# A change to a kernel

A Trainium2 kernel in raw Bass. Each change is traced through the code before it is run; then its result is given, and at the end why.

## The inputs

From the reference program:

~~~python
D_MODEL = 1024
BATCH = 1
SEQ = 256
DEPTH = 1
CHUNK = 64
N_MEM = 256
EPS = 1e-6
ROPE_THETA = 10000.0
RET_HEADS = 4
RET_DK = 64
RET_DV = 128
SWA_HEADS = 4
SWA_KV_HEADS = 2
SWA_DH = 64
SWA_WINDOW = 128
SWA_WIN_CHUNKS = SWA_WINDOW // CHUNK
MEM_HEADS = 4
MEM_DH = 64
N_EXPERTS = 32
TOP_K = 4
D_EXPERT = D_MODEL
SWIGLU_LIMIT = 7.0
SWIGLU_ALPHA = 1.702
MOE_BLOCK = 256
RET_QK_W = RET_HEADS * RET_DK
RET_V_W = RET_HEADS * RET_DV
SWA_Q_W = SWA_HEADS * SWA_DH
SWA_KV_W = SWA_KV_HEADS * SWA_DH
MEM_Q_W = MEM_HEADS * MEM_DH
MEM_KV_W = 2 * MEM_HEADS * MEM_DH
MIX_WIDTH = RET_V_W + SWA_Q_W + MEM_Q_W
IN_SPLITS = (RET_QK_W, RET_QK_W, RET_V_W, RET_V_W, SWA_Q_W, SWA_KV_W, SWA_KV_W, MEM_Q_W)
IN_WIDTH = RET_QK_W * 2 + RET_V_W * 2 + SWA_Q_W + SWA_KV_W * 2 + MEM_Q_W
kernel_name = "hybrid_retention_swa_memory_moe_block"
_drawn_inputs = setup_inputs
def setup_inputs(seed: int = 0) -> dict:
    key = jax.random.key(seed)
    ks = jax.random.split(key, 24)
    f32 = jnp.float32
    nrm = lambda k, shape, s: jax.random.normal(k, shape, f32) * s
    gain = lambda k, shape: 1.0 + 0.02 * jax.random.normal(k, shape, f32)
    x = jax.random.normal(ks[0], (BATCH, SEQ, D_MODEL), f32)
    mem = jax.random.normal(ks[1], (BATCH, N_MEM, D_MODEL), f32)
    offsets = jax.random.randint(ks[2], (BATCH, 1), 0, 64, dtype=jnp.int32) * CHUNK
    positions = (offsets + jnp.arange(SEQ, dtype=jnp.int32)[None, :]).astype(jnp.int32)
    return {
        "x": x,
        "mem": mem,
        "positions": positions,
        "g_mix": gain(ks[3], (DEPTH, D_MODEL)),
        "g_mem": gain(ks[4], (DEPTH, D_MODEL)),
        "w_in": nrm(ks[5], (DEPTH, D_MODEL, IN_WIDTH), D_MODEL ** -0.5),
        "w_mem_kv": nrm(ks[6], (DEPTH, D_MODEL, MEM_KV_W), D_MODEL ** -0.5),
        "swa_q_gain": gain(ks[7], (DEPTH, SWA_DH)),
        "swa_k_gain": gain(ks[8], (DEPTH, SWA_DH)),
        "swa_sinks": nrm(ks[9], (DEPTH, SWA_HEADS), 0.5),
        "mem_q_gain": gain(ks[10], (DEPTH, MEM_DH)),
        "mem_k_gain": gain(ks[11], (DEPTH, MEM_DH)),
        "w_out": nrm(ks[12], (DEPTH, MIX_WIDTH, D_MODEL), MIX_WIDTH ** -0.5),
        "g_ffn": gain(ks[13], (DEPTH, D_MODEL)),
        "w_router": nrm(ks[14], (DEPTH, D_MODEL, N_EXPERTS), D_MODEL ** -0.5),
        "b_router": nrm(ks[15], (DEPTH, N_EXPERTS), 0.01),
        "w_up": nrm(ks[16], (DEPTH, N_EXPERTS, D_MODEL, 2 * D_EXPERT), D_MODEL ** -0.5),
        "b_up": nrm(ks[17], (DEPTH, N_EXPERTS, 2 * D_EXPERT), 0.01),
        "w_down": nrm(ks[18], (DEPTH, N_EXPERTS, D_EXPERT, D_MODEL), D_EXPERT ** -0.5),
        "b_down": nrm(ks[19], (DEPTH, N_EXPERTS, D_MODEL), 0.01),
    }
def setup_inputs(seed=0):
    import zlib
    import numpy as np
    out = dict(_drawn_inputs(seed))
    spreads = {}
    factors = {'g_mem': 7.977,
     'swa_q_gain': 19.191,
     'swa_k_gain': 27.685,
     'swa_sinks': 8.0,
     'mem_q_gain': 6.196,
     'mem_k_gain': 5.577,
     'b_up': 36.727,
     'b_down': 42.49,
     'g_ffn': 4.505,
     'b_router': 7.242}
    for name, (base, spread) in spreads.items():
        noise = np.random.default_rng([zlib.crc32(name.encode()), seed]).standard_normal(out[name].shape)
        drawn = base * np.exp(spread * noise) if base else spread * noise
        out[name] = __import__('jax').numpy.asarray(drawn.astype(out[name].dtype))
    for name, factor in factors.items():
        out[name] = (out[name] * factor).astype(out[name].dtype)
    return out
~~~

## The kernel

This version passes the check below. Parts that the changes do not touch are left out, as marked.

~~~python
from contextlib import ExitStack
import numpy as np
import concourse.bass as bass
from concourse import mybir
P = 128
CHUNK = 64
EPS = 1e-6
ROPE_THETA = 10000.0
RET_HEADS, RET_DV = 4, 128
SWA_HEADS, SWA_KV_HEADS = 4, 2
MEM_HEADS = 4
DH = 64
TOP_K = 4
LIMIT = 7.0
ALPHA = 1.702
SCALE = DH ** -0.5
MASKED = -1e30
FAR = 1e9
SLOTS = 64
RING = 8
SLOT_COLS = 4096
F32 = mybir.dt.float32
I32 = mybir.dt.int32
U32 = mybir.dt.uint32
ALU = mybir.AluOpType
ACT = mybir.ActivationFunctionType
AX_X = mybir.AxisListType.X
TWO_PI_HI = 6.28125
TWO_PI_MID = float(np.float32(np.round((2 * np.pi - TWO_PI_HI) * 2.0 ** 20) / 2.0 ** 20))
TWO_PI_LO = float(np.float32(2 * np.pi - TWO_PI_HI - TWO_PI_MID))
ROUND = 12582912.0
PI = float(np.float32(np.pi)) - 2.0 ** -22
CONST_WIDTHS = {"ident": P, "inv": DH // 2, "band": 6, "iota": SLOTS, "before": P, "half": 2, "row": 18, "dist": 3 * P}
CONST_FIRST = P + DH // 2
CONST_AT = {}
CONST_COLS = 0
# ... lines 37 to 39 left out
DIST_AT = CONST_AT["dist"][0]
ROW_WIDTHS = {"swa_q": DH, "swa_k": DH, "mem_q": DH, "mem_k": DH, "sinks": SWA_HEADS, "b_router": 32}
ROW_AT = {}
ROW_COLS = 0
# ... lines 44 to 46 left out
def shape_constants(n_experts):
    c = np.zeros((P, CONST_COLS), np.float32)
    def put(name, a):
        lo, hi = CONST_AT[name]
        c[:a.shape[0], lo:hi] = a
# ... lines 52 to 54 left out
    for key0, frame0, frames in ((0, 0, 2 * P), (P, P, P)):
        m, n = key0 + p[:, None], frame0 + np.arange(frames)[None, :]
        dist.append(np.where(m // CHUNK <= n // CHUNK, np.abs(n - m), FAR))
    put("dist", np.concatenate(dist, 1))
    for frame0, keys in ((0, P), (P, 2 * P)):
        n, m = frame0 + p[:, None], np.arange(0, keys, CHUNK)[None, :]
        ahead = n // CHUNK - m // CHUNK
        band.append(np.where((ahead >= 0) & (ahead <= 1), 0.0, MASKED))
# ... lines 63 to 65 left out
    put("iota", np.broadcast_to(np.arange(SLOTS), (P, SLOTS)))
    put("before", p[:, None] < p[None, :])
    put("half", np.broadcast_to(np.arange(2), (P, 2)))
    pair = np.arange(18) % (n_experts // 2)
    put("row", p[:, None] % n_experts - 2.0 * pair[None, :])
    return c
def layer_kernel(nc, x, mem, positions, norm_gains, w_in, w_mem_kv, small_params, w_out, w_router, w_up, b_up,
                 w_down, b_down, constants, out):
    _, S, D = x.shape
    E = w_router.shape[2]
    F = w_down.shape[2]
    TILES = S // P
    KD = D // P
    KF = F // P
    PAIRS = E // 2
    BLOCKS = S // SLOTS
    N = 512
    MQ_BANKS = RV_BANKS = RET_O_BANKS = (2, 7)
    MEMT_BANKS = MIXED_BANKS = (0, 1, 3, 4)
    HEAD_BANKS = (5, 6, 0, 1)
    RET_BANKS = (3, 2, 7, 4)
    H2_BANKS = (2, 7, 5, 6)
    ROUTE_BANKS = (2, 5)
    LAST_BANKS = (0, 1, 2, 3)
    assert (S, D, F, E) == (256, 1024, 1024, P // 4) and mem.shape[1] == S
    MIX_CHUNKS = 8
    UP_CHUNKS = KD
    DOWN_CHUNKS = KF // 2
    PAIR_CHUNKS = UP_CHUNKS + DOWN_CHUNKS
    assert 2 * PAIR_CHUNKS % RING == 0 and PAIRS % 2 == 0
    LAPS = 2 * PAIR_CHUNKS // RING
    MIX_SLOTS = RING - 2
    OUTSIDE_UP, OUTSIDE_DOWN = 0, UP_CHUNKS
    HALF_OUTSIDE = UP_CHUNKS + 2
    FIRST_UP = 1
    BASE = MIX_CHUNKS - 2
    MIX_LOADS = (2, 2, 1, 1, 1, 1, 0, 0)
    with ExitStack() as ctx:
        def sb(name, shape, dt=F32):
            return ctx.enter_context(nc.sbuf_tensor(name, shape, dt))
        def sem(name):
            return ctx.enter_context(nc.semaphore(name))
        psum = ctx.enter_context(nc.psum_tensor("psum", [P, 8, N], F32))
        ring = sb("ring", [P, MIX_SLOTS, SLOT_COLS])
        xy = sb("xy", [P, TILES, D])
        const = sb("const", [P, DIST_AT])
        ones = sb("ones", [P, P])
        norm_gain = sb("norm_gain", [P, 3 * KD])
        param = sb("param", [P, ROW_COLS])
        wr = sb("wr", [P, KD, E])
        small = sb("small", [P, 224])
        pos_i = sb("pos_i", [P, TILES], I32)
        top_i = sb("top_i", [P, TILES, 8], U32)
        count_i = sb("count_i", [1, 1], I32)
        KIB = 256
        WORK_KIB = 88
        work = sb("work", [P, WORK_KIB * KIB])
        at = [0]
        def carve(cols):
            at[0] += cols
            assert at[0] <= WORK_KIB * KIB
            return work[:, at[0] - cols:at[0]]
        xn = carve(8 * KIB).rearrange("p (t d) -> p t d", t=TILES)
        late_start = at[0]
        hT = carve(8 * KIB).rearrange("p (k n) -> p k n", k=KD)
# ... lines 131 to 153 left out
        turns = start_cols[:, 512:512 + 2 * TILES * (DH // 2)].rearrange("p (a t n) -> p a t n", a=2, t=TILES)
        retP = xn.rearrange("p t d -> p (t d)")[:, 0:1536].rearrange("p (h n) -> p h n", h=RET_HEADS)
        rope_r = xn.rearrange("p t d -> p (t d)")[:, 0:1024].rearrange("p (t n) -> p t n", t=TILES)
        rkT = xn.rearrange("p t d -> p (t d)")[:, 1536:2048].rearrange("p (g n) -> p g n", g=2)
        rqT = mq.rearrange("p t n -> p (t n)").rearrange("p (g n) -> p g n", g=2)
        skT = tmpB[:, 768:1024]
# ... lines 160 to 165 left out
        XT = carve(4 * KIB).rearrange("p (k s) -> p k s", k=KD)
        act_start = at[0]
        actT = carve(4 * KIB).rearrange("p (k s) -> p k s", k=KF)
        sig = carve(4 * KIB)
        sel = carve(1 * KIB).rearrange("p (t s) -> p t s", t=TILES)
        gated = carve(1 * KIB).rearrange("p (t s) -> p t s", t=TILES)
        place = carve(TILES * (BLOCKS * E + 2)).rearrange("p (t c) -> p t c", t=TILES)
        assert at[0] <= cat_end
        at[0] = cat_end
        Y = carve(4 * KIB)
# ... lines 176 to 178 left out
        gates = carve(TILES * E).rearrange("p (t e) -> p t e", t=TILES)
        assert at[0] <= extra_start
        at[0] = extra_start
        slots = [ring[:, s, :] for s in range(MIX_SLOTS)] + [carve(SLOT_COLS), carve(SLOT_COLS)]
        outside_down = carve(SLOT_COLS)
        outside_up = [work[:, start:start + 2 * F] for start in (late_start, act_start)]
# ... lines 185 to 190 left out
        def cols(n):
            used[0] += n
            assert used[0] <= small.shape[1]
            return small[:, used[0] - n:used[0]]
        ss_mem, rs_mem = cols(TILES), cols(TILES)
# ... lines 196 to 213 left out
        def table(shape):
            n = int(np.prod(shape))
            at[0] += n
            assert at[0] <= 2 * F
            names = "abc"[:len(shape)]
            return tables[:, at[0] - n:at[0]].rearrange(f"p ({' '.join(names)}) -> p {' '.join(names)}",
                                                        **dict(zip(names, shape)))
# ... lines 221 to 225 left out
        def constant(name, rows=P):
            lo, hi = CONST_AT[name]
            return const[0:rows, lo:hi]
        def parameter(name):
            lo, hi = ROW_AT[name]
            return param[:, lo:hi]
# ... lines 232 to 241 left out
        slot_used = sem("slot_used")
# ... lines 243 to 251 left out
        mkv_done, mv_ready, mk_ready = sem("mkv_done"), sem("mv_ready"), sem("mk_ready")
        mq_done, mq_ready = sem("mq_done"), sem("mq_ready")
        swa_done, swa_qk_ready, sv_ready = sem("swa_done"), sem("swa_qk_ready"), sem("sv_ready")
        rqk_done, rqk_ready = sem("rqk_done"), sem("rqk_ready")
        rv_done, rv_ready = sem("rv_done"), sem("rv_ready")
        rg_done, rg_sig, rg_ready = sem("rg_done"), sem("rg_sig"), sem("rg_ready")
        turnedA, turnsA_ready = sem("turnedA"), sem("turnsA_ready")
        turnedB, turnsB_ready = sem("turnedB"), sem("turnsB_ready")
        mem_scored, mem_max_ready, mem_exp, memP_ready = (
            sem("mem_scored"), sem("mem_max_ready"), sem("mem_exp"), sem("memP_ready"))
        swa_scored, swa_max_ready, swa_exp, swaP_ready = (
            sem("swa_scored"), sem("swa_max_ready"), sem("swa_exp"), sem("swaP_ready"))
        ret_scored, retP_ready = sem("ret_scored"), sem("retP_ready")
        memP_turned, memPT_ready = sem("memP_turned"), sem("memPT_ready")
        swaP_turned, swaPT_ready = sem("swaP_turned"), sem("swaPT_ready")
        mem_read, swa_read, ret_read = sem("mem_read"), sem("swa_read"), sem("ret_read")
        cat_mem, cat_swa, ret_gated, ret_turned, cat_ret = (
            sem("cat_mem"), sem("cat_swa"), sem("ret_gated"), sem("ret_turned"), sem("cat_ret"))
        mixed, x2_ready, xn2_ready = sem("mixed"), sem("x2_ready"), sem("xn2_ready")
        h2_turned, h2T_ready, routed, top_ready, top_exp = (
            sem("h2_turned"), sem("h2T_ready"), sem("routed"), sem("top_ready"), sem("top_exp"))
        chosen_ready, gates_ready, placed, count_ready = (
            sem("chosen_ready"), sem("gates_ready"), sem("placed"), sem("count_ready"))
        gates_turned, counted = sem("gates_turned"), sem("counted")
        block_gathered, block_ready = sem("block_gathered"), sem("block_ready")
        sel_ready, gated_ready, whose_ready = sem("sel_ready"), sem("gated_ready"), sem("whose_ready")
        biased, gathered, xt_ready = sem("biased"), sem("gathered"), sem("xt_ready")
        glu_ready, lin1_ready, sig_ready, act_ready = sem("glu_ready"), sem("lin1_ready"), sem("sig_ready"), sem("act_ready")
        up_done = sem("up_done")
        up_read = sem("up_read")
        gated_turned, back_ready = sem("gated_turned"), sem("back_ready")
        act_turned, actT_ready = sem("act_turned"), sem("actT_ready")
        down_half, y_ready, combined, y_added = sem("down_half"), sem("y_ready"), sem("combined"), sem("y_added")
        w_mem_sb = ring[:, 0, :].rearrange("p (k n) -> p k n", k=KD)
        w_mq_sb = ring[:, 2, 0:2048].rearrange("p (k n) -> p k n", k=KD)
        mem_sb = ring[:, 2, 2048:4096].rearrange("p (t d) -> p t d", t=TILES)
        GROUP_SLOTS = (3, 4, 5, 1)
        w_group_sb = [ring[:, s, :].rearrange("p (k n) -> p k n", k=KD) for s in GROUP_SLOTS]
        w_out_sb = [ring[:, n, :].rearrange("p (k n) -> p k n", k=KD) for n in range(2)]
        def in_ring(u, j, first=False):
            g = BASE + u * PAIR_CHUNKS + j + (first and j < UP_CHUNKS)
            return (g + 2) % RING, g // RING - 1
        def chunk_landed(eng, h, u, j, first=False):
            s, lap = in_ring(u, j, first)
            eng.wait_ge(landed[s], h * (16 * LAPS) + 16 * (MIX_LOADS[s] + lap + 1))
            return slots[s]
        def chunks_used(q, j):
            return q * PAIR_CHUNKS + (BASE + j)
        block = ctx.enter_context(nc.Block())
        def overflowing(eng):
            eng.wait_ge(count_ready, 1)
            return eng.value_load(count_i[0:1, 0:1], min_val=0, max_val=S) > SLOTS
        def further_blocks(eng, pair):
            with eng.Fori(1, BLOCKS) as b:
                with eng.Fori(0, PAIRS) as p:
                    pair(b * PAIRS + p, p)
        def further_twos(eng, pair):
            with eng.Fori(1, BLOCKS) as b:
                with eng.Fori(0, PAIRS // 2) as h:
                    for u in range(2):
                        pair(b * (PAIRS // 2) + h, h, u)
        @block.sync
        def _(sp):
            sp.dma_start(const[:, 0:CONST_FIRST], constants[:, 0:CONST_FIRST]).then_inc(const_in, 16)
            for t in range(TILES):
# ... lines 317 to 331 left out
            def load(s, p, j):
                if j < UP_CHUNKS:
                    src = w_up[0, bass.ds(2 * p, 2), j * P:(j + 1) * P, :].rearrange("e r n -> r e n")
                    sp.dma_start(slots[s].rearrange("r (e n) -> r e n", e=2), src).then_inc(landed[s], 16)
                    return
                i = j - UP_CHUNKS
                src = w_down[0, bass.ds(2 * p, 2), 2 * i * P:(2 * i + 2) * P, :]
                if i < DOWN_CHUNKS - 1:
                    sp.dma_start(slots[s].rearrange("r (e n) -> r e n", e=2), src.rearrange("e (r k) n -> r e (k n)", k=2)
                                 ).then_inc(landed[s], 16)
                    return
                src = src.rearrange("e (r k) n -> r e k n", k=2)
                dst = slots[s].rearrange("r (e k n) -> r e k n", e=2, k=2)
                for k, done in ((0, last_half_in), (1, landed[s])):
                    sp.dma_start(dst[:, :, k], src[:, :, k]).then_inc(done, 16)
            def pair(h, expert_h, u):
                for j in range(PAIR_CHUNKS):
                    sp.wait_ge(slot_used, h * (2 * PAIR_CHUNKS) + (BASE + u * PAIR_CHUNKS + j - RING + 1))
                    load(in_ring(u, j)[0], expert_h * 2 + u, j)
            def down_half_source(e):
                i = HALF_OUTSIDE - UP_CHUNKS
                return w_down[0, e, 2 * i * P:(2 * i + 2) * P, :].rearrange("(r k) n -> r (k n)", k=2)
            def first_pair():
                ring_chunks = [j for j in range(PAIR_CHUNKS) if j not in (OUTSIDE_UP, OUTSIDE_DOWN)]
                for c, j in enumerate(ring_chunks):
                    s, _ = in_ring(0, j, True)
                    if c < 4:
                        sp.wait_ge(slot_used, c + 3)
                    elif c < 6:
                        sp.wait_ge(ret_turned, TILES)
                    else:
                        sp.wait_ge(slot_used, c + 1)
                    if j == HALF_OUTSIDE:
                        sp.dma_start(slots[s][:, 2 * F:], down_half_source(1)).then_inc(landed[s], 16)
                    else:
                        load(s, 0, j)
                    if c == 5:
                        sp.dma_start(outside_half, down_half_source(0)).then_inc(outside_half_in, 16)
                        i = OUTSIDE_DOWN - UP_CHUNKS
                        sp.dma_start(outside_down.rearrange("r (e n) -> r e n", e=2),
                                     w_down[0, 0:2, 2 * i * P:(2 * i + 2) * P, :].rearrange("e (r k) n -> r e (k n)", k=2)
                                     ).then_inc(outside_down_in, 16)
                    elif c == 7:
                        sp.wait_ge(slot_used, MIX_CHUNKS)
                        sp.wait_ge(routed, TILES)
                        for e in range(2):
                            sp.dma_start(outside_up[e], w_up[0, e, OUTSIDE_UP * P:(OUTSIDE_UP + 1) * P, :]
                                         ).then_inc(outside_up_in, 16)
            def store_result(q_end):
                for n in range(2):
                    for t in range(TILES):
                        sp.wait_ge(y_added, 4 * q_end + 2 * n + t + 1)
                        sp.dma_start(out[0, t * P:(t + 1) * P, n * N:(n + 1) * N], xy[:, t, n * N:(n + 1) * N]
                                     ).then_inc(out_written, 16)
# ... lines 386 to 399 left out
            def step(ins):
                count[0] += 1
                ins.then_inc(pool_step, 1)
                pool.wait_ge(pool_step, count[0])
            nc.gpsimd.memset(ones[:], 1.0).then_inc(ones_ready, 1)
            step(nc.gpsimd.memset(minus_half, -0.5))
            def root(name, summed, done, ss, rs, width):
                n = ss.shape[1]
                pool.wait_ge(summed, done)
                step(nc.gpsimd.tensor_scalar(ss, ss, 1.0 / width, EPS, ALU.mult, ALU.add))
                nc.gpsimd.tensor_tensor(rs, ss, minus_half[:, 0:n], ALU.pow).then_inc(rstd[name], 1)
# ... lines 411 to 420 left out
        def _(act):
# ... lines 422 to 424 left out
            def row_squares(name, src, ss, arrived, other):
                for t in range(TILES):
                    act.wait_ge(arrived[t], 16)
                    if t > 0:
                        act.wait_ge(squares[name], t)
                    nc.scalar.activation(other, src[:, t], ACT.Square, accum_out=ss[:, t:t + 1]
                                         ).then_inc(squares[name], 1)
# ... lines 432 to 434 left out
            for k in range(KD):
                if k % 2 == 0:
                    act.wait_ge(mem_turned, k // 2 + 1)
                nc.scalar.activation(memT[:, k], psum[:, MEMT_BANKS[k // 2], (k % 2) * 256:(k % 2 + 1) * 256], ACT.Copy,
                                     scale=norm_gain[:, KD + k:KD + k + 1]).then_inc(memT_ready, 1)
            act.wait_ge(rstd["x"], 1)
            act.wait_ge(squares["mem"], TILES)
# ... lines 442 to 474 left out
            def gate_sigmoid(t):
                act.wait_ge(rg_done, t + 1)
                nc.scalar.activation(rg[:, t], psum[:, 3 + t], ACT.Sigmoid, scale=rs_x[:, t:t + 1]).then_inc(rg_sig, 1)
# ... lines 478 to 524 left out
            for t in range(TILES):
# ... lines 526 to 528 left out
                act.wait_ge(rstd["ffn"], t + 1)
                nc.scalar.activation(xn[:, t], xy[:, t], ACT.Copy, scale=rs_ffn[:, t:t + 1]).then_inc(xn2_ready, 1)
                act.wait_ge(top_ready, t + 1)
                nc.scalar.activation(top_g[:, t], top_v[:, t, 0:TOP_K], ACT.Exp, bias=top_neg[:, t:t + 1],
# ... lines 533 to 536 left out
            def pair(q, p):
# ... lines 538 to 548 left out
                for n in range(2):
                    if n == 0:
                        act.wait_ge(down_half, q + 1)
                    else:
                        act.wait_ge(slot_used, chunks_used(q, PAIR_CHUNKS))
                    nc.scalar.activation(Y[:, n * N:(n + 1) * N], psum[:, 4 + n], ACT.Copy).then_inc(y_ready, 1)
            with act.Fori(0, PAIRS) as q:
# ... lines 556 to 559 left out
        def _(dve):
            V = nc.vector
            count = [0]
            def step(ins):
                count[0] += 1
                ins.then_inc(dve_step, 1)
                dve.wait_ge(dve_step, count[0])
            dve.wait_ge(params_spread, 2)
            V.tensor_copy(norm_gain[:], psum[:, 7, 0:3 * KD]).then_inc(params_ready, 1)
            V.tensor_copy(param[:], psum[:, 7, 64:64 + ROW_COLS]).then_inc(params_ready, 1)
            def turned_gain(dst, src, gain0, k0, kn, n):
                g = norm_gain[:, gain0 + k0:gain0 + k0 + kn].unsqueeze(2).to_broadcast([P, kn, n])
                return V.tensor_tensor(dst, src.rearrange("p (k n) -> p k n", k=kn), g, ALU.mult)
            dve.wait_ge(params_ready, 2)
            for i in range(4):
                dve.wait_ge(x_turned, i + 1)
                turned_gain(hT[:, 2 * i:2 * i + 2], psum[:, 3 + i], 0, 2 * i, 2, 256).then_inc(hT_ready, 1)
            dve.wait_ge(pos_in, 16)
            step(V.tensor_copy(posf, pos_i[:]))
# ... lines 579 to 598 left out
            for t in range(TILES):
                V.tensor_scalar(cosr[:, t], cos2[:, t], rs_x[:, t:t + 1], None, ALU.mult)
                last = V.tensor_scalar(sinr[:, t], sin2[:, t], rs_x[:, t:t + 1], None, ALU.mult)
            last.then_inc(rotation_ready, 1)
            def heads(a, n):
                return a.rearrange("p (h d) -> p h d", h=n)
            def per_head(a, n, width=DH):
                return a.unsqueeze(2).to_broadcast([P, n, width])
            def over_heads(a, n):
                return a.unsqueeze(1).to_broadcast([P, n, a.shape[1]])
            def head_sums(name, src, ss, done, n):
                dve.wait_ge(squares[name], done)
                V.tensor_reduce(ss, heads(src, n), AX_X, ALU.add).then_inc(sums[name], 1)
            def normed(dst, src, rs, row_rs, n):
                step(V.tensor_scalar(rs, rs, row_rs, None, ALU.mult))
                return V.tensor_tensor(heads(dst, n), heads(src, n), per_head(rs, n), ALU.mult)
            head_sums("mq", tmpA[:, 512:1024], ss_mq, 2, 8)
# ... lines 616 to 627 left out
            def rotate(dst, src, swapped, cos, sin, n):
                src, dst, swapped = heads(src, n), heads(dst, n), heads(swapped, n)
                for lo, hi in ((0, 32), (32, 64)):
                    last = V.tensor_tensor(swapped[:, :, lo:hi], src[:, :, 32 - lo:64 - lo],
                                           over_heads(sin[:, lo:hi], n), ALU.mult)
                step(last)
                step(V.tensor_tensor(dst, src, over_heads(cos, n), ALU.mult))
                return V.tensor_tensor(dst, dst, swapped, ALU.add)
# ... lines 636 to 638 left out
            for t in range(TILES):
                rs = rs_s[:, 6 * t:6 * t + 6]
                step(V.tensor_scalar(rs, rs, rs_x[:, t:t + 1], None, ALU.mult))
                V.tensor_tensor(sqk[:, t, 0:256].rearrange("p (b a d) -> p a b d", a=2, b=2),
                                psum[:, t, 0:256].rearrange("p (a b d) -> p a b d", a=2, b=2),
# ... lines 644 to 653 left out
            def gate(t):
                dve.wait_ge(rg_sig, t + 1)
                V.scalar_tensor_tensor(out=rg[:, t], in0=psum[:, 3 + t], scalar=rs_x[:, t:t + 1], in1=rg[:, t],
                                       op0=ALU.mult, op1=ALU.mult).then_inc(rg_ready, 1)
            gate(0)
            for h in range(MEM_HEADS):
                dve.wait_ge(mem_scored, h + 1)
                step(V.tensor_reduce(mem_max[:, 2 * h:2 * h + 2], psum[:, HEAD_BANKS[h]].rearrange("p (t n) -> p t n", t=2),
                                     AX_X, ALU.max))
                V.tensor_scalar(mem_neg[:, 2 * h:2 * h + 2], mem_max[:, 2 * h:2 * h + 2], -SCALE, None, ALU.mult
                                ).then_inc(mem_max_ready, 1)
            for h in range(MEM_HEADS):
                dve.wait_ge(mem_exp, 2 * h + 2)
                step(V.reciprocal(mem_inv[:, 2 * h:2 * h + 2], mem_sum[:, 2 * h:2 * h + 2]))
                for t in range(TILES):
                    V.tensor_scalar(memP[:, h, t], memP[:, h, t], mem_inv[:, 2 * h + t:2 * h + t + 1], None, ALU.mult
                                    ).then_inc(memP_ready, 1)
            def by_chunk(a):
                return a.rearrange("p (c m) -> p c m", m=CHUNK)
# ... lines 673 to 688 left out
            for h in range(SWA_HEADS):
# ... lines 690 to 693 left out
                for t, (lo, hi) in enumerate(((0, P), (P, 3 * P))):
                    V.tensor_scalar(swaP[:, h, lo:hi], swaP[:, h, lo:hi], swa_inv[:, 2 * h + t:2 * h + t + 1], None,
                                    ALU.mult).then_inc(swaP_ready, 1)
            for t in range(TILES):
# ... lines 698 to 707 left out
            def add_mixed(c):
                n, t = c // 2, c % 2
                part = xy[:, t, n * N:(n + 1) * N]
                dve.wait_ge(mixed, c + 1)
                V.tensor_tensor(part, psum[:, MIXED_BANKS[c]], part, ALU.add).then_inc(x2_ready, 1)
            def take_h2(c):
                i, t = c // 2, c % 2
                dve.wait_ge(h2_turned, c + 1)
                turned_gain(hT[:, 4 * i:4 * i + 4, t * P:(t + 1) * P], psum[:, H2_BANKS[c]], 2 * KD, 4 * i, 4, P
                            ).then_inc(h2T_ready, 1)
            def choose(t):
# ... lines 719 to 722 left out
                step(V.max(top_v[:, t], logits[:, t]))
                V.tensor_scalar(top_neg[:, t:t + 1], top_v[:, t, 0:1], -1.0, None, ALU.mult).then_inc(top_ready, 1)
                step(V.max_index(top_i[:, t], top_v[:, t], logits[:, t]))
                step(V.tensor_copy(top_x[:, t], top_i[:, t, 0:TOP_K]))
# ... lines 727 to 730 left out
            def weigh(t):
                dve.wait_ge(top_exp, t + 1)
                step(V.reciprocal(top_inv[:, t:t + 1], top_sum[:, t:t + 1]))
                step(V.tensor_scalar(top_g[:, t], top_g[:, t], top_inv[:, t:t + 1], None, ALU.mult))
                step(V.tensor_tensor(hitg[:, t], hits[:, t], top_g[:, t].unsqueeze(2).to_broadcast([P, TOP_K, E]),
                                     ALU.mult))
                V.tensor_reduce(gates[:, t], hitg[:, t].rearrange("p j e -> p e j"), AX_X, ALU.add
                                ).then_inc(gates_ready, 1)
            def build_whose(p):
                V.tensor_scalar(whose.rearrange("p (e s) -> p e s", e=2),
                                constant("half").unsqueeze(2).to_broadcast([P, 2, SLOTS]), constant("row")[:, bass.ds(p, 1)], None,
                                ALU.is_equal).then_inc(whose_ready, 1)
            build_whose(0)
# ... lines 744 to 756 left out
            step(V.scalar_tensor_tensor(out=logits, in0=psum[:, 5, 64:128].rearrange("p (t e) -> p t e", t=TILES),
                                        scalar=1.0, in1=chosen, op0=ALU.add, op1=ALU.mult))
            step(V.tensor_scalar(place[:, :, 0:E], logits, -1.0, None, ALU.add))
            def build_sel(q):
                for t in range(TILES):
                    for e in range(2):
                        last = V.tensor_scalar(sel[:, t, e * SLOTS:(e + 1) * SLOTS], constant("iota"),
                                               place[:, t, bass.ds(2 * q + e, 1)], None, ALU.is_equal)
                last.then_inc(sel_ready, 1)
            def build_gated(q, p):
                for t in range(TILES):
                    for e in range(2):
                        last = V.tensor_scalar(gated[:, t, e * SLOTS:(e + 1) * SLOTS], constant("iota"),
                                               place[:, t, bass.ds(2 * q + e, 1)], gates[:, t, bass.ds(2 * p + e, 1)],
                                               ALU.is_equal, ALU.mult)
                last.then_inc(gated_ready, 1)
            def take_gathered(q, i):
                dve.wait_ge(gathered, 2 * q + (i + 1))
                turned_gain(XT[:, 4 * i:4 * i + 4], psum[:, 6 + i], 2 * KD, 4 * i, 4, P).then_inc(xt_ready, 1)
            def add_combined(q, c, banks=(6, 7, 6, 7)):
                n, t = c // 2, c % 2
                dve.wait_ge(combined, 4 * q + (c + 1))
                part = xy[:, t, n * N:(n + 1) * N]
                V.tensor_tensor(part, psum[:, banks[c]], part, ALU.add).then_inc(y_added, 1)
            build_sel(0)
            for b in range(1, BLOCKS):
                V.tensor_scalar(place[:, :, b * E:(b + 1) * E], logits, -1.0 - b * SLOTS, None, ALU.add)
            dve.wait_ge(counted, 1)
            step(V.tensor_reduce(count_f, psum[:, 4, 256:256 + E], AX_X, ALU.max))
            V.tensor_copy(count_i[:], count_f[0:1]).then_inc(count_ready, 1)
            weigh(1)
            dve.wait_ge(block_gathered, 1)
            V.tensor_scalar(XT[:, FIRST_UP], psum[:, 5, 0:P], norm_gain[:, 2 * KD + FIRST_UP:2 * KD + FIRST_UP + 1], None,
                            ALU.mult).then_inc(block_ready, 1)
            for i in range(2):
                take_gathered(0, i)
            def lin_times_glu(part):
                V.scalar_tensor_tensor(out=lin[:, part], in0=lin[:, part], scalar=1.0, in1=glu[:, part],
                                       op0=ALU.add, op1=ALU.mult).then_inc(lin1_ready, 1)
            def pair(q, p):
                dve.wait_ge(gathered, 2 * q + 2)
                build_sel(q + 1)
                dve.wait_ge(back_ready, q + 1)
                build_gated(q, p)
                dve.wait_ge(biased, q + 1)
                build_whose(p + 1)
                for c in range(4):
                    add_combined(q, c)
                parts = [slice(i * N, (i + 1) * N) for i in range(2)]
                for i, part in enumerate(parts):
                    dve.wait_ge(up_done, 4 * q + (2 * i + 1))
                    V.tensor_scalar(glu[:, part], psum[:, i], LIMIT, None, ALU.min).then_inc(glu_ready, 1)
                    dve.wait_ge(up_done, 4 * q + (2 * i + 2))
                    V.tensor_scalar(lin[:, part], psum[:, 2 + i], LIMIT, -LIMIT, ALU.min, ALU.max).then_inc(up_read, 1)
                    if i == 0:
                        dve.wait_ge(up_read, 2 * q + 1)
                        lin_times_glu(parts[0])
                dve.wait_ge(lin1_ready, 2 * q + 1)
# ... lines 815 to 833 left out
        def _(pe):
            def turn(dst, src):
                n = src.shape[0]
                return pe.transpose(dst, src, ident[0:n, 0:n])
# ... lines 838 to 843 left out
            def turn_rows(src, banks, arrived, done):
                for t in range(TILES):
                    pe.wait_ge(arrived[t], 16)
                    for k in range(KD):
                        c = (k % 2) * 256 + t * P
                        mm = turn(psum[:, banks[k // 2], c:c + P], src[:, t, k * P:(k + 1) * P])
                        if t == TILES - 1 and k % 2 == 1:
                            mm.then_inc(done, 1)
            turn_rows(xy, (3, 4, 5, 6), x_in, x_turned)
            pe.wait_ge(params_ready, 2)
            pe.wait_ge(landed[2], 16)
            for t in range(TILES):
                for k in range(KD):
                    if t == 0 and k % 2 == 0:
                        pe.wait_ge(hT_ready, k // 2 + 1)
                    mm = pe.matmul(psum[:, MQ_BANKS[t], 0:256], hT[:, k, t * P:(t + 1) * P], w_mq_sb[:, k],
# ... lines 860 to 870 left out
            def project(n, t, b, done, steps=range(KD), used=0):
                pe.wait_ge(landed[GROUP_SLOTS[n]], 16)
                for k in steps:
                    mm = pe.matmul(psum[:, b], hT[:, k, t * P:(t + 1) * P], w_group_sb[n][:, k],
                                   start=k == 0, stop=k == KD - 1)
                    if used and k == steps[0]:
                        mm.then_inc(slot_used, used)
                if k == KD - 1:
                    mm.then_inc(done, 1)
# ... lines 880 to 886 left out
            def turn_heads(src, b, groups, done):
                for g in range(groups):
                    for t in range(TILES):
                        c = g * 256 + t * P
                        mm = turn(psum[:, b, c:c + P], src(t, g))
                mm.then_inc(done, 1)
# ... lines 893 to 922 left out
            def score_ret(h):
                r = DH * (h % 2)
                mm = pe.matmul(psum[:, RET_BANKS[h], 0:256], rkT[r:r + DH, h // 2, 0:P], rqT[r:r + DH, h // 2, :],
                               start=True, stop=True)
                if h == 0:
                    mm.then_inc(slot_used, 1)
                pe.matmul(psum[:, RET_BANKS[h], 256:384], rkT[r:r + DH, h // 2, P:2 * P], rqT[r:r + DH, h // 2, P:2 * P],
                          start=True, stop=True).then_inc(ret_scored, 1)
# ... lines 931 to 969 left out
            for g in range(2):
                pe.wait_ge(swaPT_ready, 2 * g + 2)
                for c, (t, b) in enumerate(((0, 0), (1, 0), (1, 1))):
                    for r in range(2):
                        h = 2 * g + r
                        first = g * 256 + t * P
                        mm = pe.matmul(psum[r * DH:(r + 1) * DH, 4, first:first + P], sv[:, b, g * DH:(g + 1) * DH],
                                       swaPT[:, h, c * P:(c + 1) * P], start=b == 0, stop=b == t)
            mm.then_inc(swa_read, 1)
            def mix(c, steps):
                n, t = c // 2, c % 2
                for i in steps:
                    k = (6, 7, 4, 5, 0, 1, 2, 3)[i]
                    if i == 4 and n == 0:
                        pe.wait_ge(cat_ret, t + 1)
                    mm = pe.matmul(psum[:, MIXED_BANKS[c]], catT[:, k, t * P:(t + 1) * P],
                                   w_out_sb[n][:, k], start=i == 0, stop=i == KD - 1)
                if i == KD - 1:
                    mm.then_inc(mixed, 1)
            def turn_h2(c):
                i, t = c // 2, c % 2
                pe.wait_ge(x2_ready, c + 1)
                for k in range(4):
                    first = (4 * i + k) * P
                    mm = turn(psum[:, H2_BANKS[c], k * P:(k + 1) * P], xy[:, t, first:first + P])
                    if k == 0 and c in (1, 3):
                        mm.then_inc(slot_used, 1)
                mm.then_inc(h2_turned, 1)
            def route(t):
                for k in range(KD):
                    if k % 4 == 0:
                        pe.wait_ge(h2T_ready, 2 * (k // 4) + t + 1)
                    mm = pe.matmul(psum[:, ROUTE_BANKS[t], 0:E], hT[:, k, t * P:(t + 1) * P], wr[:, k],
                                   start=k == 0, stop=k == KD - 1)
                mm.then_inc(routed, 1)
# ... lines 1005 to 1030 left out
            def bias(p, banks):
                for n in banks:
                    rows = slice(n * E, (n + 1) * E)
                    mm = pe.matmul(psum[:, n], whose[rows, :], bup_rows[rows, :], start=True, stop=False,
                                   skip_group_check=True)
                return mm
            def gather(q):
                pe.wait_ge(sel_ready, q + 1)
                for k in range(KD):
                    c = (k % 4) * P
                    for t in range(TILES):
                        mm = pe.matmul(psum[:, 6 + k // 4, c:c + P], xn[:, t, k * P:(k + 1) * P], sel[:, t],
                                       start=t == 0, stop=t == TILES - 1)
                    if k % 4 == 3:
                        mm.then_inc(gathered, 1)
            pe.wait_ge(bup_in, 16 * 4)
            pe.wait_ge(whose_ready, 1)
            bias(0, (0, 1))
            pe.wait_ge(chosen_ready, 2)
            pe.matmul(psum[:, 5, 64:128], constant("before"), chosen.rearrange("p t e -> p (t e)"), start=True, stop=False)
            pe.matmul(psum[:, 5, 96:128], ones[:], chosen[:, 0], start=False, stop=True).then_inc(placed, 1)
            bias(0, (2, 3)).then_inc(biased, 1)
            pe.matmul(psum[:, 4, 256:256 + E], ones[:], chosen[:, 0], start=True, stop=False)
            pe.matmul(psum[:, 4, 256:256 + E], ones[:], chosen[:, 1], start=False, stop=True).then_inc(counted, 1)
            pe.wait_ge(xn2_ready, 2)
            pe.wait_ge(sel_ready, 1)
            for t in range(TILES):
                mm = pe.matmul(psum[:, 5, 0:P], xn[:, t, FIRST_UP * P:(FIRST_UP + 1) * P], sel[:, t],
                               start=t == 0, stop=t == TILES - 1)
            mm.then_inc(block_gathered, 1)
            pe.wait_ge(count_ready, 1)
            for t in range(TILES):
                pe.wait_ge(gates_ready, t + 1)
                mm = turn(psum[0:E, 4, t * P:(t + 1) * P], gates[:, t])
            mm.then_inc(gates_turned, 1)
            pe.wait_ge(bdown_in, 16)
            def combine(q, c, banks=(6, 7, 6, 7)):
                n, t = c // 2, c % 2
                pe.matmul(psum[:, banks[c]], back[:, t], Y[:, n * N:(n + 1) * N], start=True, stop=True
                          ).then_inc(combined, 1)
            def pair(h, expert_h, u, first=False):
                q = h * 2 + u
                p = expert_h * 2 + u
                if not first:
                    pe.wait_ge(whose_ready, q + 1)
                    pe.wait_ge(up_read, 2 * q)
                    bias(p, range(4)).then_inc(biased, 1)
                order = list(range(UP_CHUNKS))
                if first:
                    order.remove(OUTSIDE_UP)
                    order.insert(UP_CHUNKS - 2, OUTSIDE_UP)
                    pe.wait_ge(block_ready, 1)
                    assert order[0] == FIRST_UP
                for i, j in enumerate(order):
                    if i == (1 if first else 0):
                        if first:
                            gather(0)
                        pe.wait_ge(xt_ready, 2 * q + 1)
                    elif j == UP_CHUNKS // 2:
                        pe.wait_ge(xt_ready, 2 * q + 2)
                    if i == 4:
                        pe.wait_ge(xt_ready, 2 * q + 2)
                        pe.wait_ge(y_ready, 2 * q + 2)
                        pe.wait_ge(back_ready, q + 1)
                        combine(q, 0)
                        combine(q, 1)
                    elif i == 5:
                        for c in (2, 3):
                            pe.wait_ge(y_added, 4 * q + (c - 1))
                            combine(q, c)
                    if first and j == OUTSIDE_UP:
                        pe.wait_ge(outside_up_in, 16 * 2)
                        weights = outside_up
                    else:
                        slot = chunk_landed(pe, h, u, j, first)
                        weights = [slot[:, e * 2 * F:(e + 1) * 2 * F] for e in range(2)]
                    last = i == UP_CHUNKS - 1
                    for n in (0, 2, 1, 3):
                        for e in range(2):
                            r = e * SLOTS
                            mm = pe.matmul(psum[r:r + SLOTS, n], XT[:, j, r:r + SLOTS], weights[e][:, n * N:(n + 1) * N],
                                           start=False, stop=last, skip_group_check=True)
                        if last:
                            mm.then_inc(up_done, 1)
                    if not last and not (first and j == OUTSIDE_UP):
                        mm.then_inc(slot_used, 1)
                pe.wait_ge(gated_ready, q + 1)
                turn(psum[:, 4, 0:P], gated[:, 0]).then_inc(slot_used, 1)
                turn(psum[:, 4, P:2 * P], gated[:, 1]).then_inc(gated_turned, 1)
                pe.wait_ge(y_added, 4 * q + 4)
                gather(q + 1)
                for i in range(2):
                    pe.wait_ge(act_ready, 2 * q + (i + 1))
                    for k in range(4):
                        j = 4 * i + k
                        column = 256 * (j // 2) + j % 2
                        mm = turn(psum[:, i, k * P:(k + 1) * P], sig[:, column:column + 255:2])
                    mm.then_inc(act_turned, 1)
                pe.wait_ge(back_ready, q + 2)
                for i in range(DOWN_CHUNKS):
                    if i % 2 == 0:
                        pe.wait_ge(actT_ready, 2 * q + (i // 2 + 1))
                    outside = first and UP_CHUNKS + i == OUTSIDE_DOWN
                    last = i == DOWN_CHUNKS - 1
                    slot = slots[in_ring(u, UP_CHUNKS + i)[0]]
                    if outside:
                        pe.wait_ge(outside_down_in, 16)
                        slot = outside_down
                    elif last:
                        pe.wait_ge(last_half_in, 16 * q + 16)
                    else:
                        chunk_landed(pe, h, u, UP_CHUNKS + i)
                    weights = [slot[:, e * 2 * F:(e + 1) * 2 * F] for e in range(2)]
                    if first and UP_CHUNKS + i == HALF_OUTSIDE:
                        pe.wait_ge(outside_half_in, 16)
                        weights[0] = outside_half
                    for k in range(2):
                        if last and k == 1:
                            chunk_landed(pe, h, u, UP_CHUNKS + i)
                        for n in range(2):
                            for e in range(2):
                                r = e * SLOTS
                                mm = pe.matmul(psum[r:r + SLOTS, 4 + n], actT[:, 2 * i + k, r:r + SLOTS],
                                               weights[e][:, k * D + n * N:k * D + (n + 1) * N],
                                               start=i == 0 and k == 0, stop=last and k == 1)
                            if last and k == 1 and n == 0:
                                mm.then_inc(down_half, 1)
                    if not outside:
                        mm.then_inc(slot_used, 1)
            def last_share(q_end):
                pe.wait_ge(back_ready, q_end + 1)
                for c in range(4):
                    pe.wait_ge(y_ready, 2 * q_end + (c // 2 + 1))
                    combine(q_end, c, LAST_BANKS)
            pair(0, 0, 0, True)
            pair(0, 0, 1)
            with pe.Fori(1, PAIRS // 2) as h:
                for u in range(2):
                    pair(h, h, u)
            with pe.If(overflowing(pe)):
                further_twos(pe, pair)
                last_share(BLOCKS * PAIRS)
            with pe.Else():
                last_share(PAIRS)
def kernel(**inputs):
# ... lines 1176 to 1189 left out
    args = [nc.dram_tensor(f"in_{name}", a.shape, mybir.dt.from_np(a.dtype), kind="ExternalInput").ap()
            for name, a in arrays.items()]
    out = nc.dram_tensor("out_0", arrays["x"].shape, F32, kind="ExternalOutput").ap()
# ... lines 1193 to 1196 left out
~~~

## The check

Each version is built for the chip and then run in the instruction-level simulator with its race detector on. The run must end, and the outputs must be finite and agree with the reference within bounds. A version can fail by a data race, a semaphore race, a deadlock, NaN or inf, wrong values, a read of memory that it has not written, or a refusal by the build. The simulator fills memory that was never written with NaN and refuses most reads of bytes that still belong to an earlier tile.

## Change 1, to the kernel above

~~~diff
--- before.py
+++ after.py
@@ -95,9 +95,9 @@
     assert 2 * PAIR_CHUNKS % RING == 0 and PAIRS % 2 == 0
     LAPS = 2 * PAIR_CHUNKS // RING
     MIX_SLOTS = RING - 2
-    OUTSIDE_UP, OUTSIDE_DOWN = 0, UP_CHUNKS
-    HALF_OUTSIDE = UP_CHUNKS + 2
-    FIRST_UP = 1
+    OUTSIDE_UP, OUTSIDE_DOWN = 0, UP_CHUNKS + 2
+    HALF_OUTSIDE = UP_CHUNKS + 1
+    FIRST_UP = slice(1, 3)
     BASE = MIX_CHUNKS - 2
     MIX_LOADS = (2, 2, 1, 1, 1, 1, 0, 0)
     with ExitStack() as ctx:
@@ -273,7 +273,7 @@
         chosen_ready, gates_ready, placed, count_ready = (
             sem("chosen_ready"), sem("gates_ready"), sem("placed"), sem("count_ready"))
         gates_turned, counted = sem("gates_turned"), sem("counted")
-        block_gathered, block_ready = sem("block_gathered"), sem("block_ready")
+        blocks_gathered, blocks_ready = sem("blocks_gathered"), sem("blocks_ready")
         sel_ready, gated_ready, whose_ready = sem("sel_ready"), sem("gated_ready"), sem("whose_ready")
         biased, gathered, xt_ready = sem("biased"), sem("gathered"), sem("xt_ready")
         glu_ready, lin1_ready, sig_ready, act_ready = sem("glu_ready"), sem("lin1_ready"), sem("sig_ready"), sem("act_ready")
@@ -289,7 +289,7 @@
         w_group_sb = [ring[:, s, :].rearrange("p (k n) -> p k n", k=KD) for s in GROUP_SLOTS]
         w_out_sb = [ring[:, n, :].rearrange("p (k n) -> p k n", k=KD) for n in range(2)]
         def in_ring(u, j, first=False):
-            g = BASE + u * PAIR_CHUNKS + j + (first and j < UP_CHUNKS)
+            g = BASE + u * PAIR_CHUNKS + j + (first and j < OUTSIDE_DOWN)
             return (g + 2) % RING, g // RING - 1
         def chunk_landed(eng, h, u, j, first=False):
             s, lap = in_ring(u, j, first)
@@ -785,9 +785,8 @@
             step(V.tensor_reduce(count_f, psum[:, 4, 256:256 + E], AX_X, ALU.max))
             V.tensor_copy(count_i[:], count_f[0:1]).then_inc(count_ready, 1)
             weigh(1)
-            dve.wait_ge(block_gathered, 1)
-            V.tensor_scalar(XT[:, FIRST_UP], psum[:, 5, 0:P], norm_gain[:, 2 * KD + FIRST_UP:2 * KD + FIRST_UP + 1], None,
-                            ALU.mult).then_inc(block_ready, 1)
+            dve.wait_ge(blocks_gathered, 1)
+            turned_gain(XT[:, FIRST_UP], psum[:, 5, 0:2 * P], 2 * KD, FIRST_UP.start, 2, P).then_inc(blocks_ready, 1)
             for i in range(2):
                 take_gathered(0, i)
             def lin_times_glu(part):
@@ -1054,10 +1053,12 @@
             pe.matmul(psum[:, 4, 256:256 + E], ones[:], chosen[:, 1], start=False, stop=True).then_inc(counted, 1)
             pe.wait_ge(xn2_ready, 2)
             pe.wait_ge(sel_ready, 1)
-            for t in range(TILES):
-                mm = pe.matmul(psum[:, 5, 0:P], xn[:, t, FIRST_UP * P:(FIRST_UP + 1) * P], sel[:, t],
-                               start=t == 0, stop=t == TILES - 1)
-            mm.then_inc(block_gathered, 1)
+            for k in range(2):
+                for t in range(TILES):
+                    first = (FIRST_UP.start + k) * P
+                    mm = pe.matmul(psum[:, 5, k * P:(k + 1) * P], xn[:, t, first:first + P], sel[:, t],
+                                   start=t == 0, stop=t == TILES - 1)
+            mm.then_inc(blocks_gathered, 1)
             pe.wait_ge(count_ready, 1)
             for t in range(TILES):
                 pe.wait_ge(gates_ready, t + 1)
@@ -1079,10 +1080,10 @@
                 if first:
                     order.remove(OUTSIDE_UP)
                     order.insert(UP_CHUNKS - 2, OUTSIDE_UP)
-                    pe.wait_ge(block_ready, 1)
-                    assert order[0] == FIRST_UP
+                    pe.wait_ge(blocks_ready, 1)
+                    assert order[0:2] == [1, 2]
                 for i, j in enumerate(order):
-                    if i == (1 if first else 0):
+                    if i == (2 if first else 0):
                         if first:
                             gather(0)
                         pe.wait_ge(xt_ready, 2 * q + 1)
~~~

### Trace

1. The hunks, in order.
   - Constants: `OUTSIDE_UP` stays 0, `OUTSIDE_DOWN` goes 8 to 10, `HALF_OUTSIDE` 10 to 9, `FIRST_UP` becomes `slice(1, 3)`. They touch ring slots, `outside_half` and `outside_down`.
   - Semaphores `block_gathered`, `block_ready` are renamed `blocks_gathered`, `blocks_ready`.
   - `in_ring`: the extra 1 for `first` applies when `j < OUTSIDE_DOWN` (10) instead of `j < UP_CHUNKS` (8).
   - DVE: one `tensor_scalar` into `XT[:, 1]` becomes `turned_gain` into `XT[:, 1:3]` from `psum[:, 5, 0:256]`.
   - PE: early gather of two 128-column blocks into bank 5.
   - PE `pair`: the wait has the new name, the assert covers two entries, and the `gather(0)` step moves from i = 1 to i = 2.

2. Numbers: `UP_CHUNKS` = 8, `DOWN_CHUNKS` = 4, `PAIR_CHUNKS` = 12, `BASE` = 6, `RING` = 8, `LAPS` = 3. `first_pair` skips j = 0 and j = 10, so its ring chunks are j = 1..9 and 11. With `first=True`, g is j + 7 for j = 1..9 (8..16), and 17 for j = 11. Contiguous, ten chunks, as before. Slots (g + 2) % 8: j=1 slot 2, j=2 slot 3, ..., j=7 (g=14) slot 0, j=8 (g=15) slot 1, j=9 (g=16) slot 2, j=11 (g=17) slot 3. The loading side is consistent.

3. Loads by SP for these. c=6 (j=7, slot 0) waits `slot_used` 7, c=7 (j=8, slot 1) waits 8, c=8 (j=9, slot 2) waits 9, c=9 (j=11, slot 3) waits 10. Chunk g=8 in slot 2 is used at count 9, which frees slot 2 for j=9. At j = 9, `slots[s][:, 2 * F:]` takes expert 1's half and `down_half_source(0)` goes to `outside_half`; both use i = 1, so they agree. `outside_down` takes i = 2, rows 512:768. This closes for the producer.

4. Two blocks on PE and DVE. Does the wider early gather clobber live data in bank 5? Columns 64:128 held the `before` counts; DVE reads them into `logits` ahead of `build_sel(0)`, and PE has `pe.wait_ge(sel_ready, 1)` before the gather. DVE completes in order through the `step` wait on that read, so the read is over. The two accumulation groups run one after the other, k = 0 complete before k = 1 starts, so the second start clears only bits and loses no sum. Closed.

5. `turned_gain(XT[:, FIRST_UP], psum[:, 5, 0:2 * P], 2 * KD, FIRST_UP.start, 2, P)`: the source is viewed [128, 2, 128], the gain is `norm_gain[:, 17:19]` broadcast to [128, 2, 128], the destination is XT blocks 1 and 2. One PSUM input and one SBUF input; the Trainium skill allows VectorE at most one tensor input from PSUM. Shapes match. Closed.

6. `order` = [1, 2, 3, 4, 5, 6, 0, 7], so the assert on [1, 2] holds. i = 0 and 1 read XT[1], XT[2] behind `blocks_ready`. At i = 2, `gather(0)` is issued, then the wait for `xt_ready` 1. DVE rewrites XT[0:4] only after `gathered` 1, and that increment sits on a matmul issued after those reads; the Trainium skill says matmuls complete in program order. j = 4 falls at i = 3 and waits `xt_ready` 2. No cycle: the gather precedes the wait.

7. Up part on PE: `chunk_landed(pe, h, u, j, first)` passes `first`. j = 1: slot 2, lap 0, value 16 * (1 + 0 + 1) = 32. j = 7: slot 0, lap 0, 16 * (2 + 0 + 1) = 48. These match the loads. `slot_used`: 8 before the pair, then j = 1..6 raise it to 14, j = 0 adds none, and j = 7's increment is on `turn(psum[:, 4, 0:P], gated[:, 0]).then_inc(slot_used, 1)`, giving 15.

8. Down part on PE. Is `first` passed here too? The lines are `slot = slots[in_ring(u, UP_CHUNKS + i)[0]]` and `chunk_landed(pe, h, u, UP_CHUNKS + i)`. Neither passes `first`. Formerly j >= 8 had no extra 1, so it made no difference. Now j = 8 and 9 do have one on the load side.
   - i = 0 (j = 8): PE computes g = 14, slot 0, lap 0, waits `landed[0]` 48, already met by j = 7. It reads slot 0, which held up chunk 7. The data sits in slot 1.
   - i = 1 (j = 9): PE computes g = 15, slot 1, `landed[1]` 48. It reads expert 1's half from slot 1, where j = 8 landed; the true half is in slot 2. Expert 0 comes from `outside_half`, correct.
   - i = 2 (j = 10): outside, correct.
   - i = 3 (j = 11): g = 17, slot 3, correct.
   So the wrong weights enter the first pair of experts.

9. Is slot 0 still protected while PE reads it at i = 0? SP's `pair(0, 0, 1)` call itself is left out, but the PE schedule and `pair` show what it must load: u = 1, g = 18 + j. j = 4 gives g = 22, slot 0, behind `sp.wait_ge(slot_used, h * (2 * PAIR_CHUNKS) + (BASE + u * PAIR_CHUNKS + j - RING + 1))` = 6 + 12 + 4 - 7 = 15. Count 15 is reached at the first gated transpose, before PE has even waited for `act_ready`. The DMA that rewrites all of slot 0 is then free to start, while PE still has the activation transposes, `back_ready` and `actT_ready` ahead of its reads of `slots[0]`. Nothing later makes that DMA wait on i = 0's matmuls, and PE's wait value 48 does not cover the new load (64).

10. Slot 1 likewise. i = 0 ends with `mm.then_inc(slot_used, 1)`, count 16. u = 1, j = 5 is g = 23, slot 1, waiting 6 + 12 + 5 - 7 = 16. The DMA into slot 1 is released as PE goes on to i = 1, which reads slot 1. Unordered again.

11. Could something stop the run earlier? The `slot_used` totals are unchanged: j = 8 to 16, j = 9 to 17, j = 11 to 18 = `chunks_used(0, 12)`. `landed[0]` 48 and `landed[1]` 48 do arrive, so there is no hang. All bytes read were written, so no NaN from unwritten memory. Later pairs use no `first`: u = 1 starts at g = 18, contiguous with 17. No earlier fault shows.

12. Weighing. The down loop disagrees with the loader about the slots of j = 8 and j = 9. It would give wrong values at the end, but before any comparison the refill of slot 0, released at `slot_used` 15, overlaps PE's read of slot 0 with no ordering on any schedule. The race detector should meet that first, during the first pair. The forecast is a data race in SBUF, with wrong values behind it.

Verdict before the run: it fails with a data race (chance of passing: 3 in 100).

### Result

The version failed with a data race.

~~~text
RaceCondition: Single-core race (core 0)
READ(ring) without proper synchronization with prior op WRITE(ring) that updates landed0 to 64, but this READ only waited on landed0 >= 48. The prior op is SDMA packets on HWDGE queue of SP (qSPDynamicHW) engines 0,1,2,3,4,5,6,7,8,9,10,11,12,13,14,15 (#35 on engine 0).
Prior Instruction I-106 :  SP DMACopy wait:S[slot_used]>=15 out=[dt.float32@ring_set:[[24576, 128], [2048, 2], [1, 2048]]] in=[dt.float32@in_w_up_set+5242880:[[2048, 128], [2097152, 2], [1, 2048]]] queue=qSPDynamicHW mode=Copy oob_is_err=True cce_op=AluOpType.bypass single_packet=False ant_dge_precooked=True  update:S[landed0]+=16
Current Instruction I-2113 :  PE Matmult wait:S[landed0]>=48 out=[dt.float32@psum_set+2048:[[4096, 64], [1, 512]]] in=[dt.float32@ring_set:[[24576, 128], [1, 512]], dt.float32@work_set+5120:[[22528, 128], [1, 64]]] start_tensor_calc=True stop_tensor_calc=False tile_size=(128, 64) tile_position=(0, 0) 
~~~

## Trying a fix

Step 8 found this, step 9 its refill: I-106 carries j = 4 of pair 1 into slot 0 and raises `landed0` to 64, while I-2113, the down read of j = 8, waits for 48. Both down-loop lookups need `first`; j = 11 is unaffected.

~~~diff
--- before.py
+++ after.py
@@ -1134,5 +1134,5 @@
                     outside = first and UP_CHUNKS + i == OUTSIDE_DOWN
                     last = i == DOWN_CHUNKS - 1
-                    slot = slots[in_ring(u, UP_CHUNKS + i)[0]]
+                    slot = slots[in_ring(u, UP_CHUNKS + i, first)[0]]
                     if outside:
                         pe.wait_ge(outside_down_in, 16)
@@ -1141,5 +1141,5 @@
                         pe.wait_ge(last_half_in, 16 * q + 16)
                     else:
-                        chunk_landed(pe, h, u, UP_CHUNKS + i)
+                        chunk_landed(pe, h, u, UP_CHUNKS + i, first)
                     weights = [slot[:, e * 2 * F:(e + 1) * 2 * F] for e in range(2)]
                     if first and UP_CHUNKS + i == HALF_OUTSIDE:
~~~

In the first pair, j = 8 now reads slot 1 behind `landed[1]` 48 and j = 9 reads slot 2 behind `landed[2]` 48, as loaded. Their refills wait for `slot_used` 16 and 17, raised by those chunks' own last matmuls. Later pairs keep `first` false, and no count changes. The remaining risk is a left-out line that shares bytes with the wider early block or with `outside_down`, which is now read later; that seems small. Chance of passing: 93 in 100.

The patched version passed the check.

The run confirms both edits together, not each alone; the patched version was not run on a chip. The patch cures the fault: PE now reads the slots that SP filled, adds no wait call, and gives up nothing of the change. The third down-loop lookup, `chunk_landed` under `if last and k == 1`, still omits `first`. It is right while j = 11 lies above `OUTSIDE_DOWN`.

## Why change 1 failed

The rule that decides is that a read and a DMA write of the same bytes must be ordered: either the read waits for the write, or the write is released only after the read. The refill of slot 0 has neither. A wait value computed for the wrong slot was already met and orders nothing against the refill.

Before the change the extra 1 in `in_ring` stopped at `UP_CHUNKS`, so down chunks had the same slot with or without `first`. A chip would be harmed: by the code PE multiplies the wrong weights, from bytes a DMA may be rewriting (not run).

The trace in hindsight. The forecast was right. Step 8 decided it with "Neither passes `first`", and step 9 then found the unordered pair.

The deciding steps 8 and 9 hold, as do the slots, wait values and counts of step 2 and step 3. Step 9 rested on a left-out call for the second pair, and the message's source offset 5242880 (expert 2, row block 4) settles it. Step 10's race on slot 1 follows from the printed lines and the same left-out call, but was not reported; the patched version reads slot 2 for chunk 9 and so does not have it. The wrong values of step 8 were not seen either, since the race ended the run.

To carry over. When a slot-mapping function gains a case behind a defaulted flag, list every caller on the loading and the reading side and recompute slot and wait value for the indices whose mapping moved.
